# A change to a kernel

A Trainium2 kernel in Tile. Each change is traced through the code before it is run; then its result is given, and at the end why.

## The inputs

From the reference program:

~~~python
D_MODEL = 1024
BATCH = 1
SEQ = 1024
DEPTH = 1
MLA_HEADS = 8
MLA_Q_LORA = 256
MLA_KV_LORA = 128
MLA_NOPE_DIM = 64
MLA_ROPE_DIM = 32
MLA_V_DIM = 64
ROPE_THETA = 10000.0
Q_BLOCK = 128
SC_DIM = 256
SC_WIDTH = 3
SSD_HEADS = 4
SSD_HEAD_DIM = 64
SSD_GROUPS = 2
SSD_STATE = 128
SSD_CONV_WIDTH = 4
SSD_CHUNK = 128
FFN_DIM = 2816
FFN_CONV_WIDTH = 3
NORM_EPS = 1e-6
MLA_QK_DIM = MLA_NOPE_DIM + MLA_ROPE_DIM
MLA_OUT = MLA_HEADS * MLA_V_DIM
SSD_DIM = SSD_HEADS * SSD_HEAD_DIM
SSD_CONV_DIM = SSD_DIM + 2 * SSD_GROUPS * SSD_STATE
SSD_IN = SSD_DIM + SSD_CONV_DIM + SSD_HEADS
IN_WIDTHS = (MLA_Q_LORA, MLA_KV_LORA, MLA_ROPE_DIM, SC_DIM, SC_DIM, SC_DIM, SSD_IN)
IN_SPLITS = tuple(int(v) for v in np.cumsum(IN_WIDTHS)[:-1])
D_IN = sum(IN_WIDTHS)
D_MIX = MLA_OUT + SC_DIM + SSD_DIM
N_HEADS_A = 4
HEAD_DIM_A = 64
W_A = N_HEADS_A * 2 * HEAD_DIM_A
N_HEADS_B = 4
HEAD_DIM_B = D_MODEL // 8
W_B = N_HEADS_B * HEAD_DIM_B
CONV_W = 4
MLSTM_CHUNK = 64
EPS = 1e-6
def setup_inputs(seed=0):
    out = dict(first_inputs(seed))
    for name, value in second_inputs(seed + 1).items():
        if name != "x":
            out[name + "_2"] = value
    return out
def setup_inputs(seed=0):
    import zlib
    import numpy as np
    out = dict(_drawn_inputs(seed))
    spreads = {}
    factors = {'norm_ffn_pre': 2.82,
     'norm_ffn_post': 11.037,
     'mla_q_norm': 8.0,
     'mla_kv_norm': 8.0,
     'ssd_conv_b': 7.781,
     'ssd_dt_bias': 22.368,
     'ssd_norm': 30.112,
     'norm_a_2': 111.666,
     'norm_b_2': 96.828,
     'ssd_a_log': 8.0,
     'ffn_conv_b': 4.972,
     'norm_post_2': 13.955}
    for name, (base, spread) in spreads.items():
        noise = np.random.default_rng([zlib.crc32(name.encode()), seed]).standard_normal(out[name].shape)
        drawn = base * np.exp(spread * noise) if base else spread * noise
        out[name] = __import__('jax').numpy.asarray(drawn.astype(out[name].dtype))
    for name, factor in factors.items():
        out[name] = (out[name] * factor).astype(out[name].dtype)
    return out
~~~

## The kernel

This version passes the check below. Parts that the changes do not touch are left out, as marked.

~~~python
# ... lines 1 to 6 stand in the diff
from concourse import mybir
from concourse.masks import make_identity
from concourse._compat import with_exitstack
F32 = mybir.dt.float32
F32R = mybir.dt.float32r
BF16 = mybir.dt.bfloat16
I32 = mybir.dt.int32
# ... lines 14 to 17 left out
P = 128
S = 1024
D = 1024
# ... lines 21 to 26 left out
def tile_two_blocks(ctx: ExitStack, tc: tile.TileContext, A: dict, out: bass.AP):
# ... lines 28 to 31 left out
    sm = ctx.enter_context(tc.tile_pool(name="small", bufs=6))
    wp = ctx.enter_context(tc.tile_pool(name="wts", bufs=6))
    ap = ctx.enter_context(tc.tile_pool(name="arena", bufs=33))
    dp = ctx.enter_context(tc.tile_pool(name="dram", bufs=1, space=bass.MemoryType.DRAM))
    uid = [0]
    def nm(s):
        uid[0] += 1
        return f"{s}_{uid[0]}"
    def act_tile(shape, s="t", dt=F32):
        return ap.tile(shape, dt, tag="a", name=nm(s))
    def ex_tile(shape, s="ex"):
        return ap.tile(shape, F32, tag="ex", name=nm(s), bufs=4)
    def pt_tile(shape, s="pT", dt=F32):
        return ap.tile(shape, dt, tag="pT", name=nm(s), bufs=5)
    def ss_tile(shape, s="ss"):
        return ap.tile(shape, F32, tag="ssw", name=nm(s), bufs=2)
    def small(n, s="s"):
        return sm.tile([P, n], F32, tag=f"s{n}", name=nm(s))
    def mm(o, l, r, start, stop, onto=False):
        nc.tensor.matmul(o, l, r, start=start, stop=stop, skip_group_check=onto)
    def pipeline(n, stages):
        for i in range(n + max(l for l, _ in stages)):
            for lag, f in stages:
                if 0 <= i - lag < n:
                    f(i - lag)
# ... lines 57 to 74 left out
    def rstd_of(ss, n, inv, s="r"):
        r = small(n, s)
        nc.gpsimd.tensor_scalar(out=r, in0=ss, scalar1=inv, scalar2=EPS, op0=ALU.mult, op1=ALU.add)
        nc.gpsimd.tensor_tensor(out=r, in0=r, in1=nhalf.to_broadcast([P, n]), op=ALU.pow)
        return r
    def bcast(src_row, n, dst, eng=None):
        (eng or nc.gpsimd).dma_start(out=dst, in_=src_row.partition_broadcast(P) if len(src_row.shape) == 1 else src_row.to_broadcast([P, n]))
    def gain_tile(name, mk=None, eng=None):
        g = (mk or act_tile)([P, D], "g")
        bcast(A[name], D, g, eng)
        return g
    def hl_tile(shape, s="w", dt=F32R):
        return wp.tile(shape, dt, tag="hl", name=nm(s))
    def raw_tile(shape, s="raw", dt=F32):
        return wp.tile(shape, dt, tag="raw", name=nm(s), bufs=2)
    def split(raw, hi, lo, eng=nc.vector):
        nc.scalar.copy(hi, raw)
        eng.tensor_tensor(out=lo, in0=raw, in1=hi.bitcast(F32), op=ALU.subtract)
    last_load = [None]
    def wunit(srcs, kt, n, arena=False, mk_raw=None, eng=nc.vector):
        mk = act_tile if arena else hl_tile
        raw = (mk_raw or raw_tile)([P, kt, n])
        o = 0
        for s in srcs:
            w = s.shape[1]
            last_load[0] = nc.sync.dma_start(out=raw[:, :, o:o + w], in_=s.rearrange("(k p) n -> p k n", p=P))
            o += w
        hi, lo = mk([P, kt, n], "whi", F32R), mk([P, kt, n], "wlo", F32R)
        split(raw, hi, lo, eng)
        return hi, lo
    class HT:
        def __init__(self):
            self.t = {}
        def put(self, hf, j):
            if (hf, j) not in self.t:
                self.t[hf, j] = (act_tile([P, 2, 512], "hh", F32R), act_tile([P, 2, 512], "hl", F32R))
            return self.t[hf, j]
        def hi(self, hf, k):
            return self.t[hf, k // 2][0][:, k % 2, :]
        def lo(self, hf, k):
            return self.t[hf, k // 2][1][:, k % 2, :]
    def norm_stages(get, gain, H, mk=None, on_pool=0):
# ... lines 117 to 123 stand in the diff
        def n2(t):
            xt, xn, r = st[t]
            if 2 < t < on_pool:
                nc.scalar.mul(xn, xt, r)
                nc.gpsimd.tensor_tensor(out=xn, in0=xn, in1=gain, op=ALU.mult)
            else:
                nc.vector.scalar_tensor_tensor(out=xn, in0=xt, scalar=r, in1=gain, op0=ALU.mult, op1=ALU.mult)
        def n3(t):
            hf, o = t // 4, (t % 4) * P
            xn = st.pop(t)[1]
            if callable(H):
                return H(t, xn)
            for q in range(2):
                pt = p_tr([P, 4, P])
                for k in range(4):
                    nc.tensor.transpose(out=pt[:, k, :], in_=xn[:, (4 * q + k) * P:(4 * q + k + 1) * P], identity=ident)
                for j in range(2):
                    hi, lo = H.put(hf, 2 * q + j)
                    nc.scalar.copy(hi[:, :, o:o + P], pt[:, 2 * j:2 * j + 2, :])
                    nc.vector.tensor_tensor(out=lo[:, :, o:o + P], in0=pt[:, 2 * j:2 * j + 2, :],
                                            in1=hi[:, :, o:o + P].bitcast(F32), op=ALU.subtract)
        return n1, n2, n3
    tr_tag = ["tp", 2]
    def p_tr(shape=None):
        return ps.tile(shape or [P, 512], F32, tag=tr_tag[0], name=nm("tp"), bufs=tr_tag[1])
    hooks = []
    def halfway():
        if hooks:
            hooks.pop()()
# ... lines 153 to 162 left out
    def tm_mm(o, units, H, t, some=range(8)):
        hf, c = t // 4, (t % 4) * P
        ks = []
        for hi, lo in units:
            for k in range(hi.shape[1]):
# ... lines 168 to 174 left out
    class Pairs:
# ... lines 176 to 178 left out
        def __init__(self, w, cols, B, place, start=((3, 7), (1, 2), (6, 4, 5))):
            self.w, self.cols, self.B, self.place = w, cols, B, place
            self.raw, self.lhs, self.u = {}, {}, {}
            self.made = self.done = self.ready = 0
            self.seq = [(p, n) for ns in start for p in range(2) for n in ns]
            self.seq += [(p, n) for p in range(2, len(cols)) for n in (3, 7, 1, 2, 6, 4, 5)]
            self.hold = len(self.seq)
        def load(self, p):
            self.raw[p] = {}
            for q, c0 in zip((1, 3), self.cols[p]):
                r = act_tile([P, 8, P], "raw")
                nc.sync.dma_start(out=r, in_=self.w[:, c0:c0 + P].rearrange("(k p) n -> p k n", p=P))
                self.raw[p][q], self.raw[p][q + 1] = r[:, 0:4, :], r[:, 4:8, :]
        def sums(self, p, eng):
            r = self.raw[p]
            for n, x, y, op in (("S1", 3, 4, ALU.add), ("S2", "S1", 1, ALU.subtract), ("S4", 2, "S2", ALU.subtract), ("S3", 1, 3, ALU.subtract)):
                r[n] = self.place(p, n) or pt_tile([P, 4, P], n)
# ... lines 196 to 200 left out
        def operand(self, p, n):
            if n in (3, 7, 6, 5) and "S1" not in self.raw[p]:
                self.sums(p, nc.vector)
            x = self.raw[p][{1: 1, 2: 2, 4: 4, 5: "S1", 6: "S2", 7: "S3", 3: "S4"}[n]]
            w = self.lhs[p, n] = hl_tile([P, 2, 4, P], "w")
            nc.scalar.copy(w[:, 0], x)
            nc.vector.tensor_tensor(out=w[:, 1], in0=x, in1=w[:, 0].bitcast(F32), op=ALU.subtract)
            if 0 < p < len(self.cols) - 1:
# ... lines 209 to 218 left out
        def u_tile(self, n="u"):
            self.made += 1
            return (ss_tile if self.made % 3 == 0 else ex_tile)([P, S], n)
        def pieces(self, pt):
# ... lines 223 to 225 left out
            w = self.lhs.pop((p, n))
# ... lines 227 to 232 left out
                    yield
            u = self.u
            m = {2: 3, 3: 3, 7: 7}.get(n)
            if m and (p, m) not in u:
                u[p, m] = self.u_tile()
            if n == 1:
# ... lines 239 to 244 stand in the diff
                nc.scalar.copy(f(1, 0), pt)
            elif n == 2:
# ... lines 247 to 258 stand in the diff
        def step(self, pt):
            for _ in self.pieces(pt):
                pass
            return self.seq[self.done - 1]
        def result(self, p, which):
            return self.u.pop((p, (3, 7)[which]))
        def run(self, ps, done, also={}):
            due = []
            while self.done < len(self.seq):
                p, n = self.step(ps.tile([P, 512], F32, tag="m", name=nm("m")))
                if due:
                    due.pop(0)()
# ... lines 271 to 276 left out
    def tm_weights(w, cols, kc, arena=False):
        units = []
        n = sum(c1 - c0 for c0, c1 in cols)
        k = 0
        while k < 8:
            kk = min(kc, 8 - k)
            units.append(wunit([w[k * P:(k + kk) * P, c0:c1] for c0, c1 in cols], kk, n, arena))
            k += kk
        return units
    sc_bufs = [4]
    def p_sc():
        return ps.tile([P, 512], F32, tag="sc", name=nm("sc"), bufs=sc_bufs[0])
    def soft_scores(st, key, products, n, scale, least=P):
        pts, mx = [], small(2, "mx")
        for b in range(0, n, 512):
            w = min(512, n - b)
            c = max(w, least)
            pt = p_sc()
# ... lines 295 to 301 left out
        nb = small(1, "nb")
# ... lines 303 to 305 left out
    def soft_exp(st, key, ex, scale):
        pts, nb = st[key]
        sums = small(2, "sum")
        for i, (pt, b, w) in enumerate(pts):
            nc.scalar.activation(out=ex[:, b:b + w], in_=pt[:, 0:w], func=AF.Exp, scale=scale, bias=nb, accum_out=sums[:, i:i + 1])
        st[key] = (ex, sums, len(pts))
    def soft_rs(st, key):
# ... lines 313 to 315 left out
        rs = small(1, "rs")
        nc.vector.reciprocal(out=rs, in_=sums[:, 0:1])
        return ex, rs
    c1 = ExitStack()
    cp1 = c1.enter_context(tc.tile_pool(name="const1", bufs=1))
    wd = A["ffn_w_down"][0]
    KH = 11
    TX, TY = [[dp.tile([P, D], F32, name=f"{n}{k}") for k in range(KH)] for n in ("tx", "ty")]
    def down_sums():
        st = {}
        lo, hi = slice(0, 512), slice(512, 1024)
        tt = lambda o, x, y, op: nc.gpsimd.tensor_tensor(out=o, in0=x, in1=y, op=op)
        def load(k):
            st[k] = x, y = ex_tile([P, D], "wx"), ex_tile([P, D], "wy")
            with tc.issue_after(last_load[0].ins):
                nc.sync.dma_start(out=x, in_=wd[k * P:(k + 1) * P, :])
                nc.sync.dma_start(out=y, in_=wd[(KH + k) * P:(KH + k + 1) * P, :])
        def sums(k):
            x, y = st[k]
            tt(y[:, hi], y[:, hi], x[:, hi], ALU.subtract)
            tt(x[:, hi], x[:, hi], x[:, lo], ALU.subtract)
            tt(x[:, lo], y[:, hi], x[:, lo], ALU.add)
            tt(y[:, lo], y[:, lo], x[:, lo], ALU.subtract)
        def store(k):
            for dst, t_ in zip((TX[k], TY[k]), st.pop(k)):
                nc.sync.dma_start(out=dst, in_=t_)
        for i in range(KH + 2):
            for lag, f in ((2, store), (0, load), (1, sums)):
                if 0 <= i - lag < KH:
                    f(i - lag)
            yield
    feat = cp.tile([P, 14 * 8 + 4 * 44], F32, name="feat")
    with tc.tile_pool(name="psA", bufs=3, space=PSUM) as ps:
# ... lines 349 to 363 left out
        H1 = HT()
        xts = {}
        def load_x(t):
            xts[t] = ex_tile([P, D], "x")
            nc.sync.dma_start(out=xts[t], in_=x_in[t * P:(t + 1) * P, :])
        def tmp_tile(shape, s="tmp", dt=F32):
            return hl_tile(shape, s, dt) if s != 'g' else raw_tile(shape)
# ... lines 371 to 373 left out
        g_pre = tmp_tile([P, D], "g")
        bcast(A["norm_mix_pre"], D, g_pre, nc.sync)
        raws = []
        for k in range(4):
            raws.append(act_tile([P, 2, 420], "rawA"))
# ... lines 379 to 383 left out
        bcA = act_tile([P, 1024], "bcA")
# ... lines 385 to 387 left out
        bcast(A["ssd_dt_bias"], 4, bcA[:, 640:644], nc.sync)
        bcast(A["ssd_a_log"], 4, bcA[:, 644:648], nc.sync)
        bcast(A["ssd_d"], 4, bcA[:, 648:652], nc.sync)
        cqT = [(act_tile([P, 2, 512], "cqh", F32R), act_tile([P, 2, 512], "cql", F32R)) for _ in range(2)]
        ckT = (act_tile([P, S], "ckh", F32R), act_tile([P, S], "ckl", F32R))
        dtr = cp1.tile([P, 8, 4], F32, name="dtr")
# ... lines 394 to 400 stand in the diff
        sa = {}
        def a_mm(t):
            pt = ps.tile([P, 1024], F32, tag="p2", name=nm("pA"))
            tm_mm(pt[:, :420], uA, H1, t)
            sa[t] = [pt]
        def a_sq(t):
            pt = sa[t][0]
            cn = pt_tile([P, 384], "cn")
            ss = small(2)
            nc.scalar.activation(out=cn[:, 0:256], in_=pt[:, 0:256], func=AF.Square, accum_out=ss[:, 0:1])
            nc.scalar.activation(out=cn[:, 256:384], in_=pt[:, 256:384], func=AF.Square, accum_out=ss[:, 1:2])
            nc.vector.tensor_scalar(out=ss[:, 1:2], in0=ss[:, 1:2], scalar1=2.0, scalar2=None, op0=ALU.mult)
            r = rstd_of(ss, 2, 1.0 / 256)
            sa[t] += [cn, r]
        def a_nm(t):
# ... lines 416 to 420 left out
            tmp = small(32, "krt")
# ... lines 422 to 428 left out
        def a_tr(t):
            hf, o = t // 4, (t % 4) * P
            pt, cn, r, kr = sa.pop(t)
# ... lines 432 to 444 left out
        def rotary():
# ... lines 446 to 467 left out
            nc.scalar.activation(out=tt, in_=ang, func=AF.Abs)
            nc.vector.tensor_scalar(out=tt, in0=tt, scalar1=-1.0, scalar2=math.pi / 2, op0=ALU.mult, op1=ALU.add)
            nc.scalar.activation(out=c_tm, in_=tt, func=AF.Sin)
        def rotary_q():
            cst = ss_tile([P, 8, P], "cst")
# ... lines 473 to 508 left out
        def split_uA(ks):
            for k in ks:
                uA.append((act_tile([P, 2, 420], "uAh", F32R), act_tile([P, 2, 420], "uAl", F32R)))
                nc.scalar.copy(uA[k][0], raws[k])
                (nc.gpsimd if k % 2 else nc.vector).tensor_tensor(out=uA[k][1], in0=raws[k], in1=uA[k][0].bitcast(F32), op=ALU.subtract)
        zs = [act_tile([P, 4, 256], "zs") for _ in range(2)]
        def z_mm(t):
            pt = ps.tile([P, 1024], F32, tag="p2", name=nm("pz"))
            tm_mm(pt[:, :256], uz, H1, t)
# ... lines 518 to 520 left out
        def ahead(t):
            if t + 4 < NT:
                load_x(t + 4)
            if t == 1:
                uz.extend(tm_weights(w_in, [(1184, 1440)], 4))
# ... lines 526 to 531 left out
        n1(0)
        n2(0)
        split_uA(range(2))
        n3(0)
        split_uA(range(2, 4))
        rotary()
        n1 = skip0(n1)
        n2 = skip0(n2)
        n3 = skip0(n3)
        uz, rot = [], []
        pipeline(NT, [(3, a_nm), (0, n1), (1, n2), (1, n3), (2, a_mm), (1, ahead), (2, a_sq), (3, a_tr), (3, z_mm)])
        mix = {}
        def mix_alloc(j):
            mix[j] = [act_tile([P, 2, 512], "mix") for _ in range(2)]
# ... lines 546 to 550 left out
        def fm_unit(w, c0, H):
            u = ahead_w.pop(c0)
# ... lines 553 to 561 left out
        def p_ss():
            return ps.tile([P, 512], F32, tag=ss_tag[0], name=nm("ss"), bufs=ss_tag[1])
        g = {}
        for n_ in ("dt", "adt", "dfs", "dte", "dec", "tm"):
            g[n_] = cp1.tile([P, 8, 4], F32, name=f"ssd_{n_}")
# ... lines 567 to 601 left out
        def s_a(i):
# ... lines 603 to 605 left out
            w1 = ss_tile([P, 8, P], "ssw")
            Bt, xdt, xdte, xsD = [w1[:, k, :] for k in range(4)]
            w2 = ss_tile([P, 8, P], "ssw")
# ... lines 609 to 623 left out
        def s_b(i):
# ... lines 625 to 627 left out
            w1, w2 = sd[i]
# ... lines 629 to 635 left out
        def s_c(i):
            w1, w2 = sd[i]
            nc.gpsimd.tensor_tensor(out=w2[:, 4:6, :], in0=w2[:, 2:4, :], in1=w1[:, 4, :].unsqueeze(1).to_broadcast([P, 2, P]), op=ALU.mult)
        def s_d(i):
# ... lines 640 to 642 left out
            w1, w2 = sd[i]
# ... lines 644 to 668 left out
        def s_e(c):
            y = zs[c // 4][:, c % 4, :]
            junk = pt_tile([P, 256], "junk")
            ss = small(1)
# ... lines 673 to 685 left out
        NQ = 8
# ... lines 687 to 693 left out
        def load_kv():
            raw = ex_tile([P, 8, 2, 64], "rawkv")
# ... lines 696 to 703 left out
        def load_q(g):
            raw = raw_tile([P, 2, 4, P])
# ... lines 706 to 792 left out
        for q in range(ns):
            fast = q < NQ
            t0 = 2 * q if fast else 2 * NQ + 4 * (q - NQ)
# ... lines 796 to 808 left out
        cols = [1440 + m * P for m in (0, 2, 4, 1, 3, 5)] + [c0 + i * P for i in range(2) for c0 in (672, 928, 416)]
# ... lines 810 to 812 left out
        for n_, m in enumerate((0, 2, 4)):
# ... lines 814 to 820 left out
        for n_, f in enumerate(dense):
# ... lines 822 to 833 left out
    with ExitStack() as ph:
# ... lines 835 to 840 left out
        at = {}
# ... lines 842 to 846 left out
        def a_exp(i, e):
            soft_exp(at, (i, e), ex_tile([P, S]), MLA_SCALE)
# ... lines 849 to 853 left out
        def a_tp(i, e):
            pr, qt = asteps[i]
            ex = at.pop((i, e))[0]
            tl = []
            for b in range(0, qt + 1, 4):
# ... lines 859 to 862 left out
                pT = pt_tile([P, 4, P])
# ... lines 864 to 875 left out
        def a_out(i):
            pr, qt = asteps[i]
            o = (qt % 4) * P
            nc.scalar.copy(mix[pr // 2][qt // 4][:, pr % 2, o:o + P], at.pop(i)[:, 0:P])
        na = len(asteps)
        ss_tag[:] = ["ss", 1]
# ... lines 882 to 914 left out
    x1d = dp.tile([S, D], F32, name="x1d")
    x2d = dp.tile([S, D], F32, name="x2d")
    with ExitStack() as ph:
# ... lines 918 to 920 left out
        def load_out(wname, k0, eng=lambda k: nc.vector):
            return [wunit([A[wname][0][k * P:(k + 1) * P, :]], 1, 1024, arena=k >= k0, mk_raw=act_tile, eng=eng(k)) for k in range(8)]
        def out_proj(mixed, uo, gain, src, dst, extra, order, late=()):
            st = {}
            def o_split(t):
                c = slice((t % 4) * P, (t % 4 + 1) * P)
                sh = [pt_tile([P, 4, P], "sh", F32R) for _ in range(2)]
                sl = act_tile([P, 8, P], "sl", F32R)
# ... lines 929 to 934 left out
            def o_mm(t):
                sh, sl = st[t]
                last = dst is out2 and t == order[-1]
                c2 = [slice(n * 512, (n + 1) * 512) for n in range(2)]
                pt = [p2()] * 2 if not last else [p2() for _ in range(2)]
# ... lines 940 to 945 left out
                st[t] = (c2, pt, last)
            def o_post(t):
                c2, pt, last = st[t]
                xt = ex_tile([P, D], "xr")
                nc.gpsimd.dma_start(out=xt, in_=src[t * P:(t + 1) * P, :])
                o = [ex_tile([P, D], "xo")] * 2 if not last else [ex_tile([P, D], "xo") for _ in range(2)]
                s2 = small(2)
                ss = [small(1) for _ in range(2)] if last else [s2[:, n:n + 1] for n in range(2)]
                for n, c in enumerate(c2):
                    nc.scalar.activation(out=o[n][:, c], in_=pt[n][:, c], func=AF.Square, accum_out=ss[n])
                    nc.vector.tensor_tensor(out=o[n][:, c], in0=pt[n][:, c], in1=gain[:, c], op=ALU.mult)
                nc.gpsimd.tensor_tensor(out=ss[0], in0=ss[0], in1=ss[1], op=ALU.add)
                r = rstd_of(ss[0], 1, 1.0 / D)
                for n, c in enumerate(c2):
                    nc.vector.scalar_tensor_tensor(out=o[n][:, c], in0=o[n][:, c], scalar=r, in1=xt[:, c], op0=ALU.mult, op1=ALU.add)
                    if last:
                        (nc.sync, nc.scalar)[n].dma_start(out=dst[t * P:(t + 1) * P, c], in_=o[n][:, c])
                if not last:
                    nc.gpsimd.dma_start(out=dst[t * P:(t + 1) * P, :], in_=o[0])
                st[t] = o
            pipeline(NT, [(lag, lambda i, f=f: f(order[i])) for lag, f in extra(lambda t: st.pop(t)[0]) + [(0, o_split), (1, o_mm), (1, o_post)] + late])
        uo = load_out("w_out", 3, lambda k: (nc.gpsimd, nc.vector)[k % 2])
        g_post = gain_tile("norm_mix_post", ss_tile)
        g_ffn = gain_tile("norm_ffn_pre", ss_tile)
        HB = {}
        xp = ph.enter_context(tc.tile_pool(name="ffn_x", bufs=1))
        def block_put(key, j):
            if (key, j) not in HB:
                HB[key, j] = (act_tile([P, 2, 512], "hh", F32R), act_tile([P, 2, 512], "hl", F32R))
# ... lines 975 to 980 left out
        def to_blocks(t, xn):
            c = slice((t % 4) * P, (t % 4 + 1) * P)
            pts = []
            for q in range(2):
                pt = p_tr([P, 4, P])
                for k in range(4):
                    nc.tensor.transpose(out=pt[:, k, :], in_=xn[:, (4 * q + k) * P:(4 * q + k + 1) * P], identity=ident)
                pts.append(pt)
            for j in range(2):
                v1, v2 = [pt[:, 2 * j:2 * j + 2, :] for pt in pts]
                if t >= 4:
                    if j not in T1:
                        T1[j] = raw_tile([P, 2, 512])
                    nc.scalar.copy(T1[j][:, :, c], v1)
                    block_split("22", j, v2, c)
                    t3 = pt_tile([P, 2, P], "t3")
# ... lines 997 to 1002 left out
        def to_ffn(get):
            n1, n2, n3 = norm_stages(get, g_ffn, to_blocks)
            return [(2, lead), (3, lead), (3, n2), (3, n3), (2, n1)]
        T2 = []
        def blocks(c):
            f = lambda key, j: [x.bitcast(F32)[:, :, c] for x in HB[key, j]]
            tt = lambda eng, o, x, y, op: eng.tensor_tensor(out=o, in0=x, in1=y, op=op)
            for j in range(2):
                if j == len(T2):
                    T2.append(ex_tile([P, 2, 512], "T2"))
                (h2, l2), t1, t2 = f("22", j), T1[j][:, :, c], T2[j][:, :, c]
                block_split("T1", j, t1, c)
                tt(nc.vector, t2, h2, t1, ALU.subtract)
                tt(nc.vector, t2, t2, l2, ALU.add)
                block_split("T2", j, t2, c)
                h2, l2 = f("21", j)
                tt(nc.gpsimd, t2, h2, t2, ALU.subtract)
                tt(nc.gpsimd, t2, t2, l2, ALU.add)
                block_split("T4", j, t2, c)
        up = Pairs(A["ffn_w_up"][0], [(p * P, 2816 + p * P) for p in range(22)], HB, lambda p, n: xp.tile([P, 4, P], F32, name="S1") if (p, n) == (1, "S1") else None)
        def lead(t):
            if t == 3:
                pt = p2()
                for e in range(2):
                    up.step(pt[:, e * 512:(e + 1) * 512])
        out_proj(mix, uo, g_post, x_in, x1d, to_ffn, (4, 5, 6, 7, 0, 1, 2, 3), [(1, lambda t: up.prime() if t == 3 else None)])
    gd = [dp.tile([P, S], F32, name=f"gd{m}") for m in range(22)]
    w2 = A["w_in_2"][0]
    H3 = HT()
    groups = [(2 * i, min(2, KH - 2 * i)) for i in range(6)]
    A11, A12, A21, A22 = 0, 1, 2, 3
    gq, wb, ready = {}, {}, {}
    def tt(eng, o, x, y, op=ALU.add):
        eng.tensor_tensor(out=o, in0=x, in1=y, op=op)
    SUB = ALU.subtract
    def load_g(key, i):
        hf, kh = divmod(key, 2)
        k0, n = groups[i]
        t_ = pt_tile([P, 1, 512], "g") if n == 1 else act_tile([P, 2, 512], "g") if key != A22 else (ex_tile if i < 4 else ss_tile)([P, 2, 512], "g")
        for e in range(n):
            nc.sync.dma_start(out=t_[:, e, :], in_=gd[kh * KH + k0 + e][:, hf * 512:(hf + 1) * 512])
        gq[key, i] = t_
    def loads(q, i):
# ... lines 1046 to 1052 stand in the diff
            nc.sync.dma_start(out=t_, in_=wd[r:r + m * P, n * 512:(n + 1) * 512].rearrange("(k p) n -> p k n", p=P))
        else:
            src, n = {4: (TY, 0), 5: (TX, 1), 6: (TX, 0), 7: (TY, 1)}[q]
            for e in range(m):
                nc.sync.dma_start(out=t_[:, e, :], in_=src[k0 + e][:, n * 512:(n + 1) * 512])
    def operands(q, i):
        n = groups[i][1]
        l = gq[{1: A11, 5: A21, 6: A21, 4: A22, 7: A22, 2: A12, 3: A12}[q], i]
        other = {5: A22, 6: A11, 7: A21, 3: A21}.get(q)
        if other is not None:
            tt(nc.vector, l, l, gq[other, i], ALU.add if q == 5 else SUB)
        parts = []
        for x, mk in ((l, lambda: act_tile([P, n, 512], "g", F32R)), (wb.pop((q, i)), lambda: hl_tile([P, n, 512]))):
            hi, lo = mk(), mk()
            nc.scalar.copy(hi, x)
            tt(nc.vector, lo, x, hi.bitcast(F32), SUB)
            parts += [hi, lo]
        ready[q, i] = parts
    dorder = [(q, i) for q in (1, 5, 6, 4, 7, 2, 3) for i in range(6)]
    LOAD = 5
    with ExitStack() as ph:
        ps = ph.enter_context(tc.tile_pool(name="psU", bufs=8, space=PSUM, reuse_waits="tile"))
        acc = {}
        def taps(p, which):
            u, m = up.result(p, which), 22 * which + p
            a = acc[p, which] = up.u_tile("acc")
            nc.scalar.activation(out=a, in_=u, func=AF.Identity, scale=f_ffn(2, m), bias=f_ffn(3, m))
            conv_taps(a, u, f_ffn, 3, m)
        def gated(p):
            ag, au = acc.pop((p, 0)), acc.pop((p, 1))
# ... lines 1083 to 1085 left out
        blocks(slice(0, 3 * P))
        blocks(slice(3 * P, 4 * P))
        first = {(21, 2): lambda: [loads(*x) for x in dorder[:3]],
                 (21, 6): lambda: ([loads(*x) for x in dorder[3:LOAD]], operands(*dorder[0])),
                 (21, 4): lambda: operands(*dorder[1])}
        up.run(ps, lambda p: [lambda: taps(p, 1), lambda: taps(p, 0), lambda: None, lambda: gated(p)], first)
    with ExitStack() as ph:
        ps = ph.enter_context(tc.tile_pool(name="psF", bufs=8, space=PSUM, reuse_waits="tile"))
        def p_acc():
            return ps.tile([P, 512], F32, tag="acc", name=nm("acc"))
        yq = {}
        def y_tiles(q):
            ts_ = [act_tile([P, 2, 512], "y") for _ in range(2)]
            yq[q] = [ts_[t // 2][:, t % 2, :] for t in range(4)]
            return yq[q]
        def rows_of(q, t, pt):
            c = lambda n: (yq.get(n) or y_tiles(n))[t]
            add = lambda o, x: tt(nc.vector, o, pt, x)
# ... lines 1104 to 1107 left out
            elif q == 6:
                add(c(6), c(5))
            elif q == 7:
                add(c(4), c(4))
                add(c(5), c(5))
            elif q == 2:
                add(c(1), c(1))
# ... lines 1115 to 1148 stand in the diff
        for n_, (q, i) in enumerate(dorder):
# ... lines 1150 to 1165 stand in the diff
                c = slice(t * P, (t + 1) * P)
                mm(pts[t], lh[:, k, c], rh[:, k, :], (j, k) == (0, 0) and q != 7, False, q == 7)
                mm(pts[t], lh[:, k, c], rl[:, k, :], False, False, q == 7)
                mm(pts[t], ll[:, k, c], rh[:, k, :], False, j == 5, q == 7)
                if by_token and (j, k) == some[-1]:
                    rows_of(q, t, pts[t])
                    finish(t, 0, 1)
            if i == 5:
                for t in range(0 if q == 3 else 4):
# ... lines 1175 to 1185 stand in the diff
    oaT = []
    oad, yad = [[dp.tile([P, S], F32, name=f"{n}{h}") for h in range(4)] for n in ("oad", "yad")]
    vd, od, sod = [[dp.tile([S, 256], F32, name=f"{n}{pr}") for pr in range(2)] for n in ("vd", "od", "sod")]
    qkd = [dp.tile([P, 4, S], F32, name=f"qkd{pr}") for pr in range(2)]
    zbd = [dp.tile([P, 2, S], F32, name=f"zbd{pr}") for pr in range(2)]
    gd2 = {n: [dp.tile([P, S], F32, name=f"{n}{d}") for d in range(8)] for n in ("ga", "gb")}
    c2 = ExitStack()
    cp2 = c2.enter_context(tc.tile_pool(name="const2", bufs=1, reuse_waits="tile"))
    with ExitStack() as ph:
# ... lines 1195 to 1201 left out
        def unit_half(o, w, hf, ks=range(8)):
            hi, lo = w
            for k in ks:
                mm(o, hi[:, k, :], H3.hi(hf, k), k == 0, False)
                mm(o, hi[:, k, :], H3.lo(hf, k), False, False)
                mm(o, lo[:, k, :], H3.hi(hf, k), False, k == 7)
        def fm_job(c0, sink, halves=(0, 1)):
            def run(u):
                for hf in halves:
                    o = p_sc()
# ... lines 1212 to 1216 left out
            return lambda: wunit([w2[:, c0:c0 + P]], 8, P), run
        def tm_job(c0, sink):
            def run(u):
                for t in range(NT):
                    o = p_sc()
                    for k in range(0, 8, 2):
                        tm_mm(o[:, 0:256], u, H3, t, (k, k + 1))
# ... lines 1224 to 1226 left out
            return lambda: tm_weights(w2, [(c0, c0 + 256)], 4), run
        def jobs(js):
            nxt = js[0][0]()
            for i, (_, run) in enumerate(js):
# ... lines 1231 to 1233 left out
                yield from run(cur)
        p_tp()
        bc2 = ss_tile([P, 1024], "bc2")
# ... lines 1237 to 1252 left out
        ROWS = ((slice(0, 64), slice(64, 128), 64), (slice(64, 128), slice(0, 64), 0))
        def dqk_tile(rows):
            t_ = act_tile([P, 2, 512], "dqk", F32R)
            if rows:
                for e, (_, o, _) in enumerate(ROWS):
# ... lines 1258 to 1261 left out
        def k_tiles(hf, i):
            t_ = KH[hf, i] = [dqk_tile(j) for j in range(2)]
            seqi = pt_tile([P, 512], "seqi", I32)
            nc.gpsimd.iota(seqi, pattern=[[1, 512]], base=hf * 512, channel_multiplier=0)
            for e, (_, _, z) in enumerate(ROWS):
# ... lines 1267 to 1348 left out
            def f(hf, o):
                q1, q2 = QH[hf]
                for e, (v, u, z) in enumerate(ROWS):
                    nc.scalar.copy(q1[v, e, :], o[v])
                    nc.vector.tensor_tensor(out=q1[u, e, :], in0=o[v], in1=q1[v, e, :].bitcast(F32), op=ALU.subtract)
                    nc.gpsimd.tensor_copy(q2[v, e, :], q1[v, e, :].bitcast(F32))
                    nc.gpsimd.memset(q2.bitcast(F32)[z:z + 1, e, :], sl8)
                    nc.gpsimd.tensor_scalar(out=q2[z + 32:z + 33, e, :], in0=KH[hf, 0][1].bitcast(F32)[z:z + 1, e, :], scalar1=-sl8, scalar2=1.0, op0=ALU.mult, op1=ALU.mult)
            return f
        def k_sink(h):
            def f(hf, o):
                k1, k2 = KH[hf, h % 2]
                for e, (v, u, _) in enumerate(ROWS):
                    nc.scalar.copy(k1[v, e, :], o[v])
                    nc.vector.tensor_tensor(out=k2[v, e, :], in0=o[v], in1=k1[v, e, :].bitcast(F32), op=ALU.subtract)
                    nc.scalar.copy(k1[u, e, :], o[v])
            return f
        def keep_rows(dst):
            def f(t, o):
                v = act_tile([P, 256], "vo")
                nc.scalar.copy(v, o[:, 0:256])
                nc.sync.dma_start(out=dst[t * P:(t + 1) * P, :], in_=v)
# ... lines 1371 to 1373 left out
        def project_va(j, t):
            n = 264 if j == 0 else 256
            if t // 2 not in VA:
                VA[t // 2] = act_tile([P, 2, 512], "va")
            pt = p_sc()
            tm_mm(pt[:, :n], uv[j], H3, t)
            nc.scalar.copy(VA[t // 2][:, t % 2, j * 256:(j + 1) * 256], pt[:, 0:256])
# ... lines 1381 to 1389 stand in the diff
                o = p_sc()
                unit_half(o, w, hf)
                sink(hf, o)
        q_tiles(1)
        k_tiles(1, 0)
        KH[1, 1] = KH[1, 0]
        half_units(1)
        for i in range(6):
            project_va(i // 4, i % 4)
# ... lines 1399 to 1401 left out
        for i in range(6, 8):
            project_va(i // 4, i % 4)
# ... lines 1404 to 1406 left out
        def d_scores(i, e):
            h, qt = dsteps[i]
            c = slice(qt % 4 * P, (qt % 4 + 1) * P)
            soft_scores(dt_, (i, e), lambda b: [(q[:, e, c], k[:, e, :]) for q, k in zip(QH[qt // 4], KH[b // 512, h % 2])], (qt + 1) * P, 0.125, 256)
        def d_exp(i, e):
            soft_exp(dt_, (i, e), ex_tile([P, S], "dex") if e == 0 else ss_tile([P, S], "dex"), 0.125)
# ... lines 1413 to 1420 left out
        def d_tp(i):
            qt = dsteps[i][1]
            pp = dt_.pop((i, "p"))
            tl = []
            for b in range(0, qt + 1, 4):
# ... lines 1426 to 1429 left out
                pT = pt_tile([P, 4, P])
# ... lines 1431 to 1433 left out
        def d_av(i):
            h, qt = dsteps[i]
            tl = dt_.pop((i, "T"))
# ... lines 1437 to 1440 left out
        def d_sq(i):
            pav = dt_[i, "o"]
            on = sm.tile([P, P], F32, tag="on", name=nm("on"), bufs=2)
            ss = small(1)
            nc.scalar.activation(out=on, in_=pav[:, 0:P], func=AF.Square, accum_out=ss)
            dt_[i, "o"] = (pav, on, rstd_of(ss, 1, 1.0 / P))
# ... lines 1447 to 1450 left out
        def d_out(i):
            h, qt = dsteps[i]
            tp = p_tp()
            nc.tensor.transpose(out=tp[:, 0:P], in_=dt_.pop((i, "o")), identity=ident)
# ... lines 1455 to 1465 left out
        B = {(key, j): H3.t[hf, q + j] for key, hf, q in (("11", 0, 0), ("21", 0, 2), ("22", 1, 2)) for j in range(2)}
        tt = lambda eng, o, x, y, op: eng.tensor_tensor(out=o, in0=x, in1=y, op=op)
        ADD, SUB = ALU.add, ALU.subtract
        def parts(key, j):
            return [x.bitcast(F32) for x in (H3.t[1, j] if key == "12" else B[key, j])]
        def block_of(key, j, x):
            hi, lo = B[key, j] = (act_tile([P, 2, 512], "hh", F32R), act_tile([P, 2, 512], "hl", F32R))
# ... lines 1473 to 1475 left out
        def block_T3():
            for j in range(2):
                (h, l), (h2, l2) = parts("22", j), parts("12", j)
                R.append(raw_tile([P, 2, 512]))
                tt(nc.gpsimd, R[j], h, h2, SUB)
                yield
                tt(nc.gpsimd, R[j], R[j], l, ADD)
                yield
                tt(nc.gpsimd, R[j], R[j], l2, SUB)
                block_of("T3", j, R[j])
                yield
        def block_T2():
            for j in range(2):
                h, l = parts("11", j)
                tt(nc.gpsimd, R[j], R[j], h, ADD)
                yield
                tt(nc.gpsimd, R[j], R[j], l, ADD)
                block_of("T2", j, R[j])
                yield
        def blocks_T14():
            for j in range(2):
                (h, l), t_ = parts("22", j), act_tile([P, 2, 512], "T1")
                tt(nc.vector, t_, h, R[j], SUB)
                tt(nc.vector, t_, t_, l, ADD)
                (h, l) = parts("21", j)
                tt(nc.gpsimd, R[j], h, R[j], SUB)
                tt(nc.gpsimd, R[j], R[j], l, ADD)
# ... lines 1503 to 1506 left out
        def place(p, n):
            if p == 0:
                if not Sp:
                    Sp.extend(hl_tile([P, 2, 4, P], "S", F32) for _ in range(2))
                i = ("S1", "S2", "S3", "S4").index(n)
                return Sp[i // 2][:, i % 2]
            return act_tile([P, 4, P], "S1") if (p, n) == (1, "S1") else None
        zu = Pairs(w2, zcols, B, place, ((1, 2), (3, 7), (6,), (4,), (5,)))
        zu.hold = 2
        def first_products():
            zu.load(1)
            zu.hold = 6
            for _ in range(NP):
                yield from zu.pieces(p_sc())
        tq = itertools.chain(block_T3(), block_T2())
        fill = jobs(heads)
        for i in range(nd + 4):
            if i < nd and i % 8 == 0:
                oaT.append(act_tile([P, S], "oaT"))
                if i == 24:
                    fill = itertools.chain(fill, first_products())
            def adv(j):
                n_ = rate[i // 8] if i < nd else DR
                for _ in range(n_ * (j + 1) // 4 - n_ * j // 4):
# ... lines 1531 to 1564 left out
        for _ in fill:
            pass
        zu.hold = len(zu.seq)
        for _ in tq:
# ... lines 1569 to 1571 left out
    def fetch(br, i, hf):
        if (br, i) not in mw:
            mw[br, i] = wunit([A[("w_a_2", "w_b_2")[br]][0][:, i * 256:(i + 1) * 256]], 4, 256, br == 1 and i > 0)
        if (br, i, hf) not in mgate:
            t_ = mgate[br, i, hf] = act_tile([P, 2, 512], "sg")
# ... lines 1577 to 1579 left out
    def load_ya():
        for hf in range(2):
            for j in range(2):
                t_ = ya[hf, j] = act_tile([P, 2, 512], "ya")
# ... lines 1584 to 1586 left out
        for (hf, j), t_ in ya.items():
            split(t_, *Y[0].put(hf, j))
    ld = {}
    def m_load(pr, c):
        cs = slice(c * P, (c + 1) * P)
        qk = pt_tile([P, 4, P], "qk")
        nc.sync.dma_start(out=qk, in_=qkd[pr][:, :, cs])
        vz = act_tile([P, 2, 385], "vz")
# ... lines 1595 to 1604 left out
    with ExitStack() as ph:
        ps = ph.enter_context(tc.tile_pool(name="psH", bufs=8, space=PSUM, reuse_waits="tile"))
        def act_store(p, which, func, dst):
            def f():
                t_ = zu.result(p, which)
                nc.scalar.activation(out=t_, in_=t_, func=func)
                nc.sync.dma_start(out=dst, in_=t_)
            return f
        def conv_store(p, which, m, dst):
            def f():
                t_ = zu.result(p, which)
                a = zu.u_tile("acc")
                nc.scalar.activation(out=a, in_=t_, func=AF.Identity, scale=f_qk(3, m))
                conv_taps(a, t_, f_qk, 4, m)
                nc.scalar.activation(out=a, in_=a, func=AF.Silu)
                nc.sync.dma_start(out=dst, in_=a)
            return f
        def gate_store(p, which, h):
            def f():
                t_ = zu.result(p, which)
                o = zu.u_tile("oa")
                nc.sync.dma_start(out=o, in_=oad[h])
                nc.scalar.activation(out=t_, in_=t_, func=AF.Silu)
                nc.gpsimd.tensor_tensor(out=t_, in0=t_, in1=o, op=ALU.mult)
                nc.sync.dma_start(out=yad[h], in_=t_)
# ... lines 1630 to 1643 left out
        def out_gate(pr, hf):
            t_, rows = [], slice(hf * 512, (hf + 1) * 512)
# ... lines 1646 to 1648 left out
            def gate():
                nc.scalar.activation(out=t_[0], in_=t_[0], func=AF.Sigmoid)
                nc.sync.dma_start(out=sod[pr][rows, :].rearrange("(t p) d -> p t d", p=P), in_=t_[0])
            return [load, gate]
        zu.run(ps, after, {(len(zcols) - 1, 2): early_loads, (len(zcols) - 1, 6): split_ya})
    with ExitStack() as ph:
        ps = ph.enter_context(tc.tile_pool(name="psG", bufs=2, space=PSUM, reuse_waits="tile"))
# ... lines 1656 to 1661 stand in the diff
                for x in steps[n:n + 2]:
                    fetch(*x)
                u, sg = mw[br, i], mgate.pop((br, i, hf))
                if br == 0:
                    mg[i][hf] = act_tile([P, 2, 512], "mg")
                for e in range(2):
# ... lines 1668 to 1680 left out
        fill = merge([(0, i, hf) for i in range(4) for hf in range(2)] + [(1, i, 0) for i in range(4)], p_sc)
        def adv(n):
            for _ in range(n):
                next(fill, None)
        st = {}
        CS = [C, act_tile([P, 2, 129], "ml_C1")]
        def s0(pr, c):
# ... lines 1688 to 1693 left out
            Dm = st["D", pr, c] = pt_tile([P, 2, P], "Dm")
# ... lines 1695 to 1697 left out
        def s1(pr, c):
            qk, vz = ld[pr, c]
            nc.vector.memset(vz[:, :, 128:129], 1.0)
            ws = ex_tile([P, 1024], "mlw")
# ... lines 1702 to 1708 left out
            nc.vector.scalar_tensor_tensor(out=Sm, in0=pS[:, 0:256].rearrange("p (a b) -> p a b", b=P), scalar=KS,
                                           in1=st.pop(("D", pr, c)), op0=ALU.mult, op1=ALU.mult)
# ... lines 1711 to 1714 left out
        def s2(pr, c):
# ... lines 1716 to 1749 left out
            ss = small(2)
            for e in range(2):
                ue = nd[:, e, 0:128]
                nc.vector.scalar_tensor_tensor(out=ue, in0=ue, scalar=dn[:, e, 0:1], in1=vz[:, e, 129:257], op0=ALU.mult, op1=ALU.mult)
                nc.scalar.activation(out=tin[:, e, 0:128], in_=ue, func=AF.Square, accum_out=ss[:, e:e + 1])
            rr = rstd_of(ss, 2, 1.0 / P)
# ... lines 1756 to 1759 left out
        def s3(pr, c):
            ws, nd = st.pop((pr, c))
            _, vz = ld.pop((pr, c))
# ... lines 1763 to 1769 left out
            cs = slice((c % 4) * P, (c % 4 + 1) * P)
            split(yb, *[x[:, :, cs] for x in Y[1].put(c // 4, pr)])
        nt = len(turns)
        for i in range(nt + 4):
            if 0 < i and i + 1 < nt:
                m_load(*turns[i + 1])
            for (lag, f), n in zip(((0, s0), (4, s3), (1, s1), (2, s2)), RATE):
                if 0 <= i - lag < nt:
                    f(*turns[i - lag])
                adv(n if i < nt else n + (lag in (4, 2)))
        for _ in fill:
            pass
    c2.close()
    with ExitStack() as ph:
# ... lines 1784 to 1788 left out
        for _ in merge([(1, i, 1) for i in range(4)], p_half):
            pass
        out_proj(mg, uo2, g_o2, x2d, out2, lambda get: [], range(NT), [])
# ... lines 1792 to 1798 left out
def kernel(**inputs):
    import concourse.bacc as _bacc
    from concourse.bass_utils import run_bass_kernel_spmd as _run
    nc = _bacc.Bacc("TRN2", target_bir_lowering=False, num_devices=1)
    arrays, args = {}, {}
    for name in _INS:
        a = np.ascontiguousarray(inputs[name])
        arrays[f"in_{name}_dram"] = a
        args[name] = nc.dram_tensor(f"in_{name}_dram", a.shape, mybir.dt.from_np(a.dtype), kind="ExternalInput").ap()
    out = nc.dram_tensor("out_0_dram", (1, S, D), F32, kind="ExternalOutput").ap()
# ... lines 1809 to 1812 left out
~~~

## The check

Each version is built for the chip and then run in the instruction-level simulator with its race detector on. The run must end, and the outputs must be finite and agree with the reference within bounds. A version can fail by a data race, a semaphore race, a deadlock, NaN or inf, wrong values, a read of memory that it has not written, or a refusal by the build. The simulator fills memory that was never written with NaN and refuses most reads of bytes that still belong to an earlier tile. Tile gives a tile its slot at its first write; tiles of one tag take their slots in the order in which the code first writes them, while other ready work may be reordered; a deadlock over slots is found when the kernel is built.

## Change 1, to the kernel above

~~~diff
--- before.py
+++ after.py
@@ -1,6 +1,6 @@
 import itertools
 import math
-from contextlib import ExitStack
+from contextlib import ExitStack, nullcontext
 import numpy as np
 import concourse.bass as bass
 import concourse.tile as tile
@@ -117,7 +117,7 @@
         st = {}
         def n1(t):
             xt = get(t)
-            xn = (mk or ex_tile)([P, D], "xn")
+            xn = mk(t) if mk else ex_tile([P, D], "xn")
             ss = small(1)
             nc.scalar.activation(out=xn, in_=xt, func=AF.Square, accum_out=ss)
             st[t] = (xt, xn, rstd_of(ss, 1, 1.0 / D))
@@ -239,6 +239,7 @@
                 u[p, 1] = raw_tile([P, 512]) if p > 1 or self.seq[0] != (0, 1) else self.u_tile()
             f = lambda q, h: u[p, q][:, h * 512:(h + 1) * 512]
             add = lambda o, x: nc.vector.tensor_tensor(out=o, in0=pt, in1=x, op=ALU.add)
+            last = p == len(self.cols) - 1
             if n in (3, 7):
                 nc.scalar.copy(f(n, 1), pt)
             elif n == 1:
@@ -247,12 +248,12 @@
                 add(f(3, 0), f(1, 0))
             elif n == 6:
                 add(f(1, 0), f(1, 0))
-                nc.gpsimd.tensor_tensor(out=f(7, 1), in0=f(7, 1), in1=f(1, 0), op=ALU.add)
+                (nc.vector if last else nc.gpsimd).tensor_tensor(out=f(7, 1), in0=f(7, 1), in1=f(1, 0), op=ALU.add)
             elif n == 4:
                 add(f(7, 0), f(7, 1))
             else:
                 add(f(1, 0), f(1, 0))
-                add(f(7, 1), f(7, 1))
+                self.tail = add(f(7, 1), f(7, 1))
                 t_ = u.pop((p, 1))
                 nc.gpsimd.tensor_tensor(out=f(3, 1), in0=f(3, 1), in1=t_[:, 0:512], op=ALU.add)
             yield
@@ -394,7 +395,7 @@
         krp = [cp1.tile([P, 64], F32, name=f"krp{i}") for i in range(2)]
         for i in range(2):
             nc.vector.memset(krp[i], 0.0)
-        n1, n2, n3 = norm_stages(lambda t: xts.pop(t), g_pre, H1, ss_tile, 8)
+        n1, n2, n3 = norm_stages(lambda t: xts.pop(t), g_pre, H1, lambda t: ss_tile([P, D], "xn"), 8)
         trig = act_tile([P, 6, 8, 16], "trig")
         ang, rn, tt, c_tm, s_tm, ns_tm = [trig[:, i] for i in range(6)]
         CS = act_tile([P, S], "CS")
@@ -1046,7 +1047,7 @@
         for key in {1: (A11,), 5: (A21, A22), 2: (A12,)}.get(q, ()):
             load_g(key, i)
         k0, m = groups[i]
-        t_ = wb[q, i] = (raw_tile if i % 3 == 2 else lambda shape: act_tile(shape, "raw"))([P, m, 512])
+        t_ = wb[q, i] = {2: raw_tile, 5: lambda shape: pt_tile(shape, "raw")}.get(i, lambda shape: act_tile(shape, "raw"))([P, m, 512])
         if q in (1, 2, 3):
             kh, n = {1: (0, 0), 2: (1, 0), 3: (1, 1)}[q]
             r = (kh * KH + k0) * P
@@ -1115,34 +1116,36 @@
             else:
                 add(c(6), c(6))
         fin = {}
-        def f_1(t, ys, g1):
-            xt = ex_tile([P, D], "xr")
+        def f_x(t):
+            mk = ex_tile if t not in (2, 3) else lambda shape, n: hl_tile(shape, n, F32)
+            xt = mk([P, D], "xr")
             nc.sync.dma_start(out=xt, in_=x1d[t * P:(t + 1) * P, :])
-            o = ex_tile([P, D], "xo")
-            ss = small(2)
-            for n in range(2):
-                nc.scalar.activation(out=o[:, n * 512:(n + 1) * 512], in_=ys[n], func=AF.Square, accum_out=ss[:, n:n + 1])
+            fin[t] = (xt, mk([P, D], "xn"), small(2))
+        def f_half(t, n, y):
+            xt, xn, ss = fin[t]
+            c = slice(n * 512, (n + 1) * 512)
+            nc.scalar.activation(out=xn[:, c], in_=y, func=AF.Square, accum_out=ss[:, n:n + 1])
+            tt(nc.vector, y, y, gains[0][:, c], ALU.mult)
+        def f_1(t, ys):
+            for n in range(2 if t >= 4 else 1):
+                f_half(t, 1 - n, ys[1 - n])
+            ss = fin[t][2]
             nc.gpsimd.tensor_tensor(out=ss[:, 0:1], in0=ss[:, 0:1], in1=ss[:, 1:2], op=ALU.add)
-            fin[t] = (xt, o, rstd_of(ss[:, 0:1], 1, 1.0 / D), ys)
-        def f_2(t, g1):
-            xt, o, r, ys = fin[t]
+            fin[t] = (*fin[t], rstd_of(ss[:, 0:1], 1, 1.0 / D), ys)
+        def f_2(t):
+            xt, xn, _, r, ys = fin[t]
             for n in range(2):
                 c = slice(n * 512, (n + 1) * 512)
-                nc.vector.scalar_tensor_tensor(out=o[:, c], in0=ys[n], scalar=r, in1=g1[:, c], op0=ALU.mult, op1=ALU.mult)
-            nc.gpsimd.tensor_tensor(out=o, in0=o, in1=xt, op=ALU.add)
-            fin[t] = o
-        FIN = ((0, lambda t: f_1(t, [yq[4][t - 4], yq[5][t - 4]] if t >= 4 else [yq[1][t], yq[6][t]], gains[0])),
-               (1, lambda t: f_2(t, gains[0])), (2, lambda t: m1(t)), (3, lambda t: m2(t)), (4, lambda t: m3(t)))
+                nc.vector.scalar_tensor_tensor(out=xt[:, c], in0=ys[n], scalar=r, in1=xt[:, c], op0=ALU.mult, op1=ALU.add)
+            nc.scalar.dma_start(out=x2d[t * P:(t + 1) * P, :], in_=xt)
+        FIN = ((0, lambda t: f_1(t, [yq[4][t - 4], yq[5][t - 4]] if t >= 4 else [yq[1][t], yq[6][t]])),
+               (1, f_2), (2, lambda t: norm[0](t)), (3, lambda t: norm[1](t)), (4, lambda t: norm[2](t)))
         gains, norm = [], []
-        m1 = lambda t: norm[0](t)
-        m2 = lambda t: norm[1](t)
-        m3 = lambda t: norm[2](t)
-        def finish(s_, t0, every):
+        def finish(s_, t0, every, lags=(0, 1, 2, 3, 4)):
             for lag, f in FIN[::-1]:
                 t, r = divmod(s_ - lag, every)
-                if r == 0 and 0 <= t < 4:
+                if r == 0 and 0 <= t < 4 and lag in lags:
                     f(t0 + t)
-        p_acc(), p_acc()
         tr_tag[:] = ["acc", 8]
         G = 2
         banks = {}
@@ -1150,16 +1153,26 @@
             if n_ + LOAD < len(dorder):
                 loads(*dorder[n_ + LOAD])
             if n_ + 2 < len(dorder):
-                operands(*dorder[n_ + 2])
+                with tc.issue_after(up.tail.ins) if n_ < 4 else nullcontext():
+                    operands(*dorder[n_ + 2])
             if i == 0:
                 pts = banks[q] = banks.pop(6) if q == 7 else [p_acc() for _ in range(4)]
             by_token = q == 3 and i >= 6 - G
             if q in (2, 3):
-                finish((6 if q == 3 else 0) + i - 1, 4, 2)
+                s_ = (6 if q == 3 else 0) + i
+                if s_ % 2 == 0 and s_ < 8:
+                    f_x(4 + s_ // 2)
+                finish(s_ - 1, 4, 2)
+            if n_ == len(dorder) - 4:
+                uv = [tm_weights(w2, [(1280, 1536)], 4, arena=True)]
             if n_ == len(dorder) - 2:
-                uv = [tm_weights(w2, [(1280, 1536)], 4, arena=True)]; uv.insert(0, tm_weights(w2, [(1024, 1280), (4608, 4616)], 3))
+                uv.insert(0, tm_weights(w2, [(1024, 1280), (4608, 4616)], 3))
             if by_token and i < 5:
                 continue
+            if by_token:
+                for t in range(4):
+                    f_x(t)
+                    f_half(t, 0, yq[1][t])
             some = [(j, k) for j in (range(6 - G, 6) if by_token else (i,)) for k in range(groups[j][1])]
             for t, (j, k) in ([(t, x) for t in range(4) for x in some] if by_token else [(t, x) for x in some for t in range(4)]):
                 lh, ll, rh, rl = ready[q, j]
@@ -1175,11 +1188,7 @@
                     rows_of(q, t, pts[t])
                 if q == 7:
                     gains += [gain_tile("norm_ffn_post", ss_tile), gain_tile("norm_pre_2", ss_tile)]
-                    n1_, n2_, n3_ = norm_stages(lambda t: fin[t], gains[1], H3)
-                    def n1d(t):
-                        n1_(t)
-                        nc.scalar.dma_start(out=x2d[t * P:(t + 1) * P, :], in_=fin[t])
-                    norm += [n1d, n2_, n3_]
+                    norm += norm_stages(lambda t: fin[t][0], gains[1], H3, lambda t: fin[t][1])
         tr_tag[:] = ["tp", 2]
     LAM0 = 0.8 - 0.6 * math.exp(-0.0)
     KS = 128.0 ** -0.5
@@ -1381,9 +1390,9 @@
             if j == 0:
                 nc.vector.tensor_tensor(out=gts[:, t, :], in0=pt[:, 256:264], in1=bc2[:, 256:264], op=ALU.add)
         for i in range(8):
-            if i < 5:
+            project_va(1 - i // 4, 4 + i % 4)
+            if i < 4:
                 finish(4 + i, 0, 1)
-            project_va(1 - i // 4, 4 + i % 4)
         first_units = [wunit([w2[:, c0:c0 + P]], 8, P, True) for c0 in (0, 512)]
         def half_units(hf):
             for w, sink in zip(first_units, (q_sink(0), k_sink(0))):
@@ -1656,6 +1665,7 @@
         pj_bufs[0] = 4
         RATE = (1, 1, 1, 1)
         sc_bufs[0] = 2
+        p_sc()
         mg = [[None] * 2 for _ in range(4)]
         def merge(steps, ps_tile):
             for n, (br, i, hf) in enumerate(steps):
~~~

### Trace

1. Hunks, in order.
 - The import adds `nullcontext`.
 - `n1` takes `mk(t)`; the first caller becomes `lambda t: ss_tile([P, D], "xn")`.
 - `pieces`: for the last pair, step 6's sum moves from Pool to Vector; step 5 keeps `self.tail`.
 - `loads`: the weight tile of group 5 moves from tag `raw` to tag `pT`.
 - The finish stages are rewritten: `f_x`, `f_half`, `f_1`, `f_2`, tags `ex` and `hl`, gain multiplied into `y` in place. Two bare `p_acc()` calls go.
 - `operands` sits under `issue_after(up.tail.ins)` for `n_ < 4`; the first `uv` set moves from `n_` 40 to 38.
 - `norm` takes the stages directly, with `fin[t][0]` and `fin[t][1]`.
 - `project_va` now precedes `finish`, which runs for `i < 4`.
 - A bare `p_sc()` is added.

2. `mk` callers. `to_ffn` passes no `mk`, so `ex_tile` is used. The other two callers pass one-argument lambdas. No printed caller passes the old form.

3. Pairs. Is `self.tail` set before use? `add` is a lambda that returns the instruction; the `else` arm is n = 5, and `seq` ends with (21, 5), so `up.run` has set it. The `.ins` field is used the same way on a DMA's return in `last_load[0].ins`. The Vector sum for `last` has SBUF operands only, which is legal.

4. Could `issue_after` close a cycle? It adds edges on Vector from `operands` of dorder[2..5] to `tail`. `tail` needs the (21, 5) product and `u` tiles, all written earlier in the code, and writes no new tile. The hl and act tiles of those operands come later in tag order. The edges point backwards only.

5. `pT`, 5 slots of 2 KiB; group 5 has n = 1, so `[P, 1, 512]` float32 is 2048 bytes and fits. First trip: `loads(1,5)` at n_ = 0 takes A11 and raw; `operands(1,5)` at n_ = 3 frees raw. At n_ = 6, `loads(5,5)` adds A21, A22 and raw: A11 + 3 = 4. At n_ = 12 the raw of (6,5) comes after (5,5) was read at n_ = 9: again 4. Last: at n_ = 30 A12 and raw join A21, since A22's last reader (7,5) ran at n_ = 27; at n_ = 36 it is A21, A12, raw. The maximum is 4 of 5.

6. `ex`, 4 slots, two per token. q = 2 starts at n_ = 30; A22's four ex tiles were last read by `operands(7,3)` at n_ = 25. `f_x` for 4, 5, 6, 7 comes at s_ = 0, 2, 4, 6. At s_ = 3 tokens 4 and 5 hold all four. At s_ = 4 the load of xr6 needs xr4, whose last reader is n2(4).
 `finish(3)` in that same trip issues n2(4) after `f_x(6)`. Does n2(4) need anything behind that load on the sync queue? It needs f_2(4), n1(4) and gain tiles, all coded earlier, with no later sync DMA among them. So the load merely waits. xn6 is first written at s_ = 5, where `FIN[::-1]` issues n3(4) ahead of f_1(6). The last is n3(7) at `finish(10)`, s_ = 11, before `f_x(0)` in the same trip, so tokens 0 and 1 find four slots.

7. `hl`, 6 slots, for tokens 2 and 3 (four tiles of 4 KiB, the size of an existing `[P, 2, 4, P]` float32 tile). At n_ = 41 `ready[3,4]` and `ready[3,5]` hold four; token 2 takes the other two. xr3 and xn3 must wait until the products of t = 3 have read (3,4) or (3,5), yet `f_half(3, 0)` stands before those products. Is that a cycle? The products need `ready` (written at n_ ≤ 39) and the four `pts` banks already held. Between the tokens the code issues `rows_of` and `finish(t, 0, 1)`, whose lags at s ≤ 3 reach no n3, so no PE instruction waits on Scalar. The PE drains, slots free, Scalar goes on. It costs time but does not deadlock.

8. Arithmetic. For t ≥ 4, `f_1` calls `f_half` for 1 and 0; for t < 4 only for 1, half 0 having been done in the by-token prologue. Is `yq[1]` final there? q = 2 does `add(c(1), c(1))` at its i = 5, and q = 3 touches only `c(6)`. `yq[4]` and `yq[5]` are final after q = 7. Square reads y before `tt` scales it, and Tile orders that write after the read. Both columns of `ss` are written before the Pool sum. `f_2` gives y·gain·r + x in `xt`, which goes to x2d, and n1 reads `fin[t][0]`, the same tile. This equals the former result up to rounding order.

9. Names. `fin[t]` grows from three to five entries; `f_2` unpacks five, and the norm stages read entries 0 and 1. `gains` and `norm` are filled at q = 7, before q = 2 calls `finish`. `norm += norm_stages(...)` extends a list by a tuple. `ALU.mult` goes to the five-argument `tt` defined before this phase. n1 overwrites `xn`, whose squares are no longer needed.

10. Arena, 33 slots, with uv early. At n_ = 38 `operands(40)` has read the last g tiles of groups 0 to 4, and f_2(7) is issued at s_ = 8, ahead of uv. Held: H3 half 1, 8; yq 1 and 6, 4; ready (3,2) to (3,4), 6; uv, 4: 22. `operands(41)` adds 2. At n_ = 40 three units add 6 after (3,2), (3,3) have gone: 26. In the next phase the (3,*) tiles are gone: 8 + 10 uv + 4 yq = 22; VA[2] makes 23, H3 half 0 makes 31. Then yq leaves, VA[3] and `first_units` join: 16 + 10 + 2 + 4 = 32. It fits in the printed lines.

11. The new order in the next phase. `project_va(1, 4..7)` reads H3 half 1, written by n3(4..7) in the previous phase. Does `finish` for 4 to 7 still do everything? s = 7 gives lag 4, t = 3; s = 8 would give nothing. Half 0 is written before later code reads it. `bc2` needs an ss slot: gains[0] is last read in f_1(3), earlier in the code.

12. The bare calls. A tile never written gets no slot, so removing `p_acc()` and adding `p_sc()` neither adds nor removes a write. PSUM in q = 2 and 3: 4 product banks plus 2 transposes, of 8. Same-bank accesses of two engines are serialized by Tile's dependencies; all new PSUM use keeps the existing pattern, and the new Square and multiply read SBUF `y`.

13. Small tiles. `s2` holds four tokens' sums at n_ = 41, of 6 slots. `s1` holds only r and n1's pair for neighbouring tokens.

14. Weighing: no fault was found. The riskiest new access is the token-3 pair in tag `hl`, requested before the products that free its slots; it closes because those `mm` lines need only `ready[q, j]` and `pts[t]`. The omitted lines of the next phase leave some doubt. The forecast is a pass.

Verdict before the run: it passes the check (chance of passing: 83 in 100).

### Result

The version deadlocked.

~~~text
DeadlockException: Deadlock detected!
Tile bc2_2131_11167 (needed by I-11168, InstDMACopy from kernel.py::81) is waiting for a slot of tag 'ssw' of pool 'arena' (bufs=2); all of that tag's slots are held by g_1997_10474, g_1998_10476.
Tile xr_2116_11029 (needed by I-11030, InstDMACopy from kernel.py::1122) is waiting for a slot of tag 'hl' of pool 'wts' (bufs=6); all of that tag's slots are held by whi_2100_10981, whi_2103_10988, whi_2106_10995, wlo_2101_10982, wlo_2104_10989, wlo_2107_10996.
Tile raw_2208_11931 (needed by I-11932, InstDMACopy from kernel.py::100) is waiting for a slot of tag 'raw' of pool 'wts' (bufs=2); all of that tag's slots are held by raw_2202_11919, raw_2205_11925.
If the tiles on a line above must be live at the same time, raise bufs= for their tag or give some of them another tag.
  line 1819, in kernel: with tile.TileContext(nc, schedule_with_timeline_sim=True) as tc:
~~~

## Trying a fix

The decisive line of the message is the second: xr_2116, loaded in `f_x`, wants tag `hl`, whose six slots hold three `whi`/`wlo` pairs. Those are no operands of `ready`: `tm_weights(..., 3)` without `arena` cuts eight blocks into 3, 3 and 2, hence three `hl` pairs, coded at n_ = 40, before `f_x(2)` at n_ = 41. `project_va(0, t)` reads them for all tokens, 0 to 3 included, so they wait for H3 half 0. That half needs n3(2) and n3(3), hence the tiles of `f_x`: a cycle. Steps 7 and 10 put these six in the arena. bc2 waits behind it, as tokens 2 and 3 still read both gains; raw_2208 is likely downstream too. A repair needs four 4 KiB slots outside `hl`; the arena has them, and the order of the `uv` loads stays.

~~~diff
--- before.py
+++ after.py
@@ -1118,5 +1118,5 @@
         fin = {}
         def f_x(t):
-            mk = ex_tile if t not in (2, 3) else lambda shape, n: hl_tile(shape, n, F32)
+            mk = ex_tile if t not in (2, 3) else act_tile
             xt = mk([P, D], "xr")
             nc.sync.dma_start(out=xt, in_=x1d[t * P:(t + 1) * P, :])
~~~

Tokens 2 and 3 no longer wait for `uv`. The arena holds at n_ = 41: H3 half 1, 8; yq, 4; `ready`, 4; early `uv`, 4; the new tiles, 4: 24 of 33. In the next phase, without `ready`, 20 plus two VA tiles and H3 half 0 make 30. Three slots remain for left-out lines before n3(3), which are the main risk. `first_units` comes later and can wait safely. The raw line might hide a second fault, but a pass is likelier. Chance of passing: 77 in 100.

The patched version passed the check.

The run confirms that taking tokens 2 and 3 out of `hl` cures the fault: the cycle is gone, and all of the check passes; the patched version was not run on a chip. The `uv` order stays. Given up are the use of `hl` for these tokens and four arena slots until n3(3). "Steps 7 and 10 put these six in the arena" holds for step 10 alone; step 7 leaves them out. The waits for `raw` and `ssw` went with the cycle, so neither needed a cure of its own.

## Why change 1 failed

By the check's text, tiles of one tag are first written in code order, so a later request for a full tag waits for an earlier holder's last reader. That reader must not need the requested tile. Before the change `uv[0]` held the same tag, but `xr` and `xo` were `ex` tiles, so no stage that makes H3 half 0 waited for `uv[0]` to be read.

On a chip. The build stops while the instructions are being ordered, so no program exists and nothing reaches a chip.

On a chip. The build stops while the instructions are being ordered, so no program exists and nothing reaches a chip.

The trace in hindsight. Step 7 counted "`ready[3,4]` and `ready[3,5]` hold four; token 2 takes the other two". It left out the `uv[0]` tiles written between `operands(41)` at `n_` 39 and `f_x(2)` at `n_` 41, which take the other two slots and then the four that the products free.

Step 10's "At n_ = 40 three units add 6" charges these tiles to the wrong tag: the call has no `arena=True`, and `mk = act_tile if arena else hl_tile` decides. Its "10 uv" should be 4, so its 26 and the later sums of 22, 23, 31 and 32 are each 6 too high. With the four tiles of tokens 2 and 3 added, the patched version still fits.

Step 11 let `bc2` pass because f_1(3) is earlier in the code, but that read frees the slot only if tokens 2 and 3 ever get theirs. Step 14 repeated step 7's closure. The default argument of `tm_weights` and the later `project_va(i // 4, i % 4)` are both printed and showed the cycle.

To carry over. When a change moves tiles to another tag, list every tile of that tag written between the counted holders and the new request, following default arguments to the allocator, and trace each holder's last reader. If too few of those readers can run without data made from the new tiles, the slots form a cycle.
